# A change to a kernel

A Trainium2 kernel in raw Bass. Each change is traced through the code before it is run; then its result is given, and at the end why.

## The inputs

From the reference program:

~~~python
D_MODEL = 1024
BATCH = 1
SEQ = 256
DEPTH = 2
GRID_W = 64
N_MEM = 256
HEAD_DIM = 64
NORM_EPS = 1e-6
MEM_HEADS = 4
MEM_DIM = MEM_HEADS * HEAD_DIM
MIX_DIM = D_MODEL - MEM_DIM
NA_HEADS = MIX_DIM // HEAD_DIM
NA_WIN_H = 8
NA_WIN_W = 16
NA_QBLK_W = 16
NA_KBLK_W = NA_QBLK_W + NA_WIN_W
NA_IN = 3 * MIX_DIM + MEM_DIM
GLA_HEADS = 4
GLA_DK = MIX_DIM // 2 // GLA_HEADS
GLA_DV = MIX_DIM // GLA_HEADS
GLA_GATE_RANK = 16
GLA_TAU = 16.0
GLA_CHUNK = 64
GLA_IN = 2 * GLA_HEADS * GLA_DK + 2 * MIX_DIM + 2 * GLA_GATE_RANK + MEM_DIM
N_GROUPS = 4
EXPERTS_PER_GROUP = 8
N_EXPERTS = N_GROUPS * EXPERTS_PER_GROUP
TOP_K = 2
EXPERT_FF = 512
MOE_BLOCK = 256
N_NA_LAYERS = (DEPTH + 1) // 2
N_GLA_LAYERS = DEPTH // 2
kernel_name = "hybrid_na_gla_hmoe_encoder"
_drawn_inputs = setup_inputs
def setup_inputs(seed: int = 0) -> dict:
    key = jax.random.key(seed)
    ks = jax.random.split(key, 21)
    nrm = lambda k, shape, s: jax.random.normal(k, shape, jnp.float32) * s
    D = D_MODEL
    return {
        "x": nrm(ks[0], (BATCH, SEQ, D), 1.0),
        "mem": nrm(ks[1], (BATCH, N_MEM, D), 1.0),
        "mem_norm": 1.0 + nrm(ks[2], (D,), 0.02),
        "final_norm": 1.0 + nrm(ks[3], (D,), 0.02),
        "norm_mix": 1.0 + nrm(ks[4], (DEPTH, D), 0.02),
        "norm_ffn": 1.0 + nrm(ks[5], (DEPTH, D), 0.02),
        "w_mem_kv": nrm(ks[6], (DEPTH, D, 2 * MEM_DIM), D ** -0.5),
        "w_out": nrm(ks[7], (DEPTH, D, D), D ** -0.5),
        "na_w_in": nrm(ks[8], (N_NA_LAYERS, D, NA_IN), D ** -0.5),
        "na_rpb": nrm(ks[9], (N_NA_LAYERS, NA_HEADS, 2 * NA_WIN_H - 1, 2 * NA_WIN_W - 1), 0.1),
        "gla_w_in": nrm(ks[10], (N_GLA_LAYERS, D, GLA_IN), D ** -0.5),
        "gla_gate_up": nrm(ks[11], (N_GLA_LAYERS, 2, GLA_GATE_RANK, GLA_HEADS * GLA_DK), GLA_GATE_RANK ** -0.5),
        "gla_gate_bias": nrm(ks[12], (N_GLA_LAYERS, 2, GLA_HEADS * GLA_DK), 0.1),
        "gla_out_norm": 1.0 + nrm(ks[13], (N_GLA_LAYERS, GLA_DV), 0.02),
        "moe_w_group": nrm(ks[14], (DEPTH, D, N_GROUPS), D ** -0.5),
        "moe_b_group": nrm(ks[15], (DEPTH, N_GROUPS), 0.01),
        "moe_w_router": nrm(ks[16], (DEPTH, D, N_EXPERTS), D ** -0.5),
        "moe_b_router": nrm(ks[17], (DEPTH, N_EXPERTS), 0.01),
        "moe_w1": nrm(ks[18], (DEPTH, N_EXPERTS, D, EXPERT_FF), D ** -0.5),
        "moe_w3": nrm(ks[19], (DEPTH, N_EXPERTS, D, EXPERT_FF), D ** -0.5),
        "moe_w2": nrm(ks[20], (DEPTH, N_EXPERTS, EXPERT_FF, D), EXPERT_FF ** -0.5),
    }
def setup_inputs(seed=0):
    import zlib
    import numpy as np
    out = dict(_drawn_inputs(seed))
    spreads = {}
    factors = {'mem_norm': 8.0,
     'final_norm': 27.043,
     'moe_b_group': 29.672,
     'na_rpb': 4.206,
     'gla_gate_up': 4.6,
     'gla_gate_bias': 8.0,
     'gla_out_norm': 31.44,
     'moe_b_router': 8.0,
     'norm_ffn': 2.672}
    for name, (base, spread) in spreads.items():
        noise = np.random.default_rng([zlib.crc32(name.encode()), seed]).standard_normal(out[name].shape)
        drawn = base * np.exp(spread * noise) if base else spread * noise
        out[name] = __import__('jax').numpy.asarray(drawn.astype(out[name].dtype))
    for name, factor in factors.items():
        out[name] = (out[name] * factor).astype(out[name].dtype)
    return out
~~~

## The kernel

This version passes the check below. Parts that the changes do not touch are left out, as marked.

~~~python
from contextlib import ExitStack
import concourse.bass as bass
from concourse import mybir
F32 = mybir.dt.float32
I32 = mybir.dt.int32
U32 = mybir.dt.uint32
ALU = mybir.AluOpType
ACT = mybir.ActivationFunctionType
AX_X = mybir.AxisListType.X
P = 128
D = 1024
T = 256
TT = T // P
KC = D // P
EPS = 1e-6
GRID = 64
DH = 64
MIX = 768
NPAIR = 6
MPAIR = 2
RPB_H, RPB_W = 15, 31
NA_DR = 6
HG, DK, DV, CH = 4, 96, 192, 64
NCH = T // CH
NG, EG = 4, 8
NE = NG * EG
FF = 512
E4 = 4
CAP = 32
NQ = NE // E4
SELS = 2 * NQ + 2
FILLS = 12
SLOT = 4096
SLOTS = 11
EXTRA, EXTRA_AT, KEPT = 11, 3, 2240
XSLOTS = 8
PAIRS = NQ // 2
KV_AT, FNORM_AT = 3, 4
ORDER = ((1, 2, 3, 4, 5, 7, 8, 0, 6, 9), (3, 9, 0, 1, 2, 7, 10, 8, 6, 4, 5))
SLICED = [(0,)] + [()] * (NQ - 2) + [(2,)]
LAPS = 2 * FILLS // XSLOTS
PIECES = ((0, 512, 6, (4, 6)), (512, 256, 7, (5, 7)), (768, 256, 3, (0, 1)))
BIG = 1e30
CHOSEN = 1024.0
C_ID, C_ONE, C_TRI, C_IOTA, C_IOTAM, C_THR, C_NAM, C_MF, C_MB = 0, 128, 256, 384, 416, 448, 456, 520, 584
C_END = 648
NBANK = {0: (0, 2), 1: (4, 6), 2: (4, 6), 4: (6, 4)}
SEAM = ((4, 6), (2, 3))
KB, VB, WOB, OB, KSTB = (0, 3), (1, 3), ((0, 2), (4, 2)), (2, 0), (0, 1, 7, 6)
LGB, POSB, CNTB = (4, 6), (5, 7), 2
XS_NTH = {1: 0}
MASKS = 6
HALF, WIDE = MIX // 2, MIX // 2 + 32
HALF_D = D // 2
GAIN = {0: 0, 1: 1, 2: 5, 3: 3, 4: 6}
N1 = NPAIR + MPAIR
SMALL = 16 * 15
GATE_UPS = 16 * 8
GATES = GATE_UPS + 16
def make_consts():
    import numpy as np
    c = np.zeros((P, C_END), np.float32)
    c[:, C_ID:C_ID + P] = np.eye(P)
    c[:, C_ONE:C_ONE + P] = 1.0
    c[:, C_TRI:C_TRI + P] = np.triu(np.ones((P, P)), 1) - CHOSEN * np.eye(P)
    c[:, C_IOTA:C_IOTA + 32] = np.arange(32)
    c[:, C_IOTAM:C_IOTAM + 32] = np.arange(32) - CHOSEN
    c[:, C_THR:C_THR + 8] = CAP * (np.arange(8) + 1)
    col = GRID - 1 - np.arange(P) % GRID
    start = np.clip(col - 8, 0, GRID - 16)
    key = np.arange(GRID)
    inside = (key[None] >= start[:, None]) & (key[None] < start[:, None] + 16)
    c[:, C_NAM:C_NAM + GRID] = np.where(inside, 0.0, -BIG)
    j = np.arange(P) % CH
    i = np.arange(CH)
    c[:, C_MF:C_MF + CH] = i[None] >= j[:, None]
    c[:, C_MB:C_MB + CH] = i[None] <= j[:, None]
    return c
def build(nc, x, mem, mem_norm, final_norm, norm_mix, norm_ffn, w_mem_kv, w_out, na_w_in, na_rpb, gla_w_in,
          gla_gate_up, gla_gate_bias, gla_out_norm, moe_w_group, moe_b_group, moe_w_router, moe_b_router,
          moe_w1, moe_w3, moe_w2, consts, out):
    with ExitStack() as ctx:
        def sb(name, shape, dt=F32):
            return ctx.enter_context(nc.sbuf_tensor(name, shape, dt))
        def sem(name):
            return ctx.enter_context(nc.semaphore(name))
        ring = sb("ring", [P, SLOTS * SLOT])
        cst = sb("cst", [P, C_END])
        gcol = sb("gcol", [P, 7, KC])
        wlog = sb("wlog", [P, 2, KC, NG + NE])
        rbias = sb("rbias", [P, 2, NG + NE])
        gbias = sb("gbias", [DK, 2, HG])
        xres = sb("xres", [P, TT, D])
        xs = sb("xs", [P, TT, D])
        st = sb("st", [P, 96])
        scrap = sb("scrap", [P, 2])
        first8 = sb("first8", [P, TT, 8], U32)
        top8 = sb("top8", [P, TT, 8])
        at8 = sb("at8", [P, TT, 2])
        st_dec = sb("st_dec", [DK, 2, HG * NCH])
        nround = sb("nround", [P, 2], I32)
        roundf = sb("roundf", [P, 1])
        eps = sb("eps", [P, 1])
        work = sb("work", [P, KEPT + SLOT])
        tail = work[:, KEPT + SLOT - 2048:KEPT + SLOT]
        def cut(base, off, *dims, parts=P):
            n = 1
            for v in dims:
                n *= v
            assert off + n <= base.shape[1]
            v = base[0:parts, off:off + n]
            if len(dims) == 1:
                return v
            names = "abcde"[:len(dims)]
            return v.rearrange(f"p ({' '.join(names)}) -> p {' '.join(names)}",
                               **{names[i]: dims[i] for i in range(1, len(dims))})
        ps = ctx.enter_context(nc.psum_tensor("ps", [P, 8, 512], F32))
        ident = cst[:, C_ID:C_ID + P]
# ... lines 119 to 149 left out
        state = [[cut(work, (3 * d + i) * HG * DV, HG, DV, parts=DK) for i in range(3 - d)] for d in range(2)]
        state[1].append(cut(ring, 10 * SLOT + 2560, HG, DV, parts=DK))
        gnorm = cut(ring, 10 * SLOT + 3328, DV)
# ... lines 153 to 204 left out
        s_cst2 = sem("further_constants_in")
        s_memv = sem("memory_v_weights_in")
        s_gup0 = sem("gup_zeroed")
        s_gate = sem("gate_weights_in")
# ... lines 209 to 292 left out
        B1 = PRE0 + NQ * FILLS + 1
# ... lines 294 to 312 left out
        kv_slot = slot_of(0, KV_AT * FILLS)
# ... lines 314 to 342 left out
        fills0, there0 = expert_fills(0, NQ * FILLS + 1, PRE0)
# ... lines 344 to 350 left out
        fills1, there1 = expert_fills(1, NQ * FILLS, PRE1)
# ... lines 352 to 367 left out
        class Extra:
# ... lines 369 to 373 left out
            def used(self, pair, n):
                return pair * (2 * FILLS) + (XSLOTS + n)
# ... lines 376 to 380 left out
        def first_fill(l, g):
            return g * FILLS + (l == 0 and g >= KV_AT)
# ... lines 383 to 388 left out
        def small_loads():
            loads = [(gcol[:, 3, :], norm_mix[1].rearrange("(k p) -> p k", p=P))]
            for l in range(2):
                loads += [(gcol[:, 2 + 2 * l, :], norm_ffn[l].rearrange("(p k) -> p k", k=KC)),
# ... lines 393 to 395 left out
                          (rbias[:, l, 0:NG], moe_b_group[l:l + 1, :].to_broadcast([P, NG])),
                          (rbias[:, l, NG:NG + NE], moe_b_router[l:l + 1, :].to_broadcast([P, NE]))]
            assert SMALL == 16 * (len(loads) + 2)
            return loads
        def gate_loads():
            return [
                (gup[32 * h + 16 * d:32 * h + 16 * d + 16, d * DK:(d + 1) * DK], gla_gate_up[0, d][:, h * DK:(h + 1) * DK])
                for d in range(2) for h in range(HG)]
        block = ctx.enter_context(nc.Block())
        @block.sync
        def _(sp):
            for a in range(TT):
                sp.dma_start(mem_tokens[:, a, :], mem[0, a * P:(a + 1) * P, :]).then_inc((s_mem, ring_in[9])[a], 16)
            def free(l, n):
                slots = main[l].slots
                earlier = [i for i in range(n) if slots[i] == slots[n]]
                if earlier:
                    sp.wait_ge(ring_used, main[l].used(0, earlier[-1] + 1))
                elif (l, slots[n]) != (0, 10):
                    sp.wait_ge(*(free0, free1)[l][slots[n]])
            def load(rn, slot, l, g, f, sliced):
                w, i = f // 4, f % 4
                whole = (w1v, w3v, w2v)[w][l]
                if w in sliced:
                    dst = slot_view(slot).rearrange("p (e n) -> p e n", e=E4)
                    src = whole[:, bass.ds(g * E4, E4), i * 1024:i * 1024 + 1024]
                else:
                    dst = slot_view(slot).unsqueeze(1)
                    src = whole[:, bass.ds(g * E4 + i, 1), :]
                sp.dma_start(dst, src).then_inc(rn.ring_in[slot], 16)
            def further(l, n0):
                sp.wait_ge(rt_n, l + 1)
                lo, hi = rounds(sp, l)
                with sp.If(hi > lo):
                    sp.wait_ge(ring_used, main[l].used(0, n0))
                    with sp.Fori(lo, hi) as r:
                        with sp.Fori(0, PAIRS) as pair:
                            for s in range(2):
                                for f in range(FILLS):
                                    n = s * FILLS + f
                                    slot, _ = extra.fill(0, n)
                                    sp.wait_ge(more_used, extra.used(r * PAIRS + pair, n - XSLOTS + 1))
                                    load(extra, slot, l, pair * 2 + s, f, ())
                    sp.wait_ge(again[l], 3)
                    sp.sem_inc(sp_spare, 1)
            def experts(l):
                for g in range(NQ):
                    n0 = first_fill(l, g)
                    if g == NQ - 1:
                        further(l, n0)
                    if l == 0 and g == KV_AT:
                        free(0, n0 - 1)
                        sp.dma_start(kvw[1], rows(w_mem_kv[1], 256, 512)).then_inc(ring_in[kv_slot], 16)
                    order = [f for f in range(FILLS)]
                    if (l, g) == (1, 0):
                        order = [f for f in order if f != EXTRA_AT]
                        order.insert(EXTRA_AT + 3, EXTRA_AT)
                    for f in order:
                        if l == 0 and g == 0 and main[0].slots[f] == 7:
# ... lines 455 to 464 stand in the diff
                            dst = half_columns(slot)
                            src = w2v[l][:, g * E4:g * E4 + E4, 2 * D:4 * D].rearrange("p e (j n) -> p j e n", j=2)
                            for i in ((0,), (1, 2))[half]:
                                c0, n, _, _ = PIECES[i]
                                for j in range(2):
                                    there = ring_in[slot] if j == 1 and i != 1 else piece_in[i]
                                    sp.dma_start(dst[:, j, :, c0 - 512 * half:c0 - 512 * half + n],
                                                 src[:, j, :, c0:c0 + n]).then_inc(there, 16)
                            continue
                        load(main[l], main[l].slots[n0 + f], l, g, f, SLICED[g])
            sp.sem_inc(more_used, XSLOTS)
            for half in range(2):
                k = slice(4 * half, 4 * half + 4)
                sp.dma_start(kvw[0][:, k, 0:256], rows(w_mem_kv[0], 0, 256)[:, k, :]).then_inc(ring_in[(8, 0)[half]], 16)
            sp.dma_start(kvw[0][:, :, 256:512], rows(w_mem_kv[0], 256, 512)).then_inc(s_memv, 16)
            sp.dma_start(xres[:], x[0].rearrange("(a p) d -> p a d", p=P)).then_inc(s_x, 16)
            sp.dma_start(cst[:, 256:C_END], consts[:, 256:C_END]).then_inc(s_cst2, 16)
            sp.dma_start(mqw0, rows(win0, 3 * MIX, 3 * MIX + 256)).then_inc(ring_in[2], 16)
            sp.dma_start(vw0, rows(win0, 2 * MIX, 3 * MIX)).then_inc(ring_in[1], 16)
            for q in range(NPAIR // 2):
                for t in range(2):
                    c0 = t * MIX + q * 2 * P
                    sp.dma_start(qkw2[q][t], rows(win0, c0, c0 + 2 * P)).then_inc(ring_in[3 + q], 16)
                if q == 0:
                    for r in range(2):
                        for i in range(NA_DR):
                            src = bass.AP(tensor=na_rpb.tensor,
                                          offset=na_rpb.offset + (i + 5 - r) * RPB_W + 15 - (GRID - 1),
                                          ap=[[1, GRID], [RPB_H * RPB_W, 2 * NPAIR], [1, GRID]])
                            sp.dma_start(rpbt[64 * r:64 * r + 64, :, i, :], src).then_inc(s_rpb, 16)
            sp.dma_start(wow[0][1], wo_src[0][1]).then_inc(ring_in[6], 16)
            with nc.allow_non_contiguous_dma(reason="gains and 768 gate biases, feature on the partition"):
                for dst, src in small_loads():
                    sp.dma_start(dst, src).then_inc(s_small, 16)
                for d in range(2):
                    sp.dma_start(gbias[:, d, :], gla_gate_bias[0, d].rearrange("(h p) -> p h", p=DK)).then_inc(s_small, 16)
            sp.wait_ge(ring_used, 1)
            sp.dma_start(wow[0][0], wo_src[0][0]).then_inc(ring_in[0], 16)
            experts(0)
            def last_use(slot):
                n = max(i for i in range(len(fills0)) if fills0[i] == slot)
                return PRE0 + n + 1
            sp.wait_ge(ring_used, last_use(6))
            for half in range(2):
                k, there = slice(4 * half, 4 * half + 4), ring_in[(EXTRA, 6)[half]]
                sp.dma_start(vw1[0][:, k, 0:HALF], chunk_rows(win1, MIX, MIX + HALF)[:, k, :]).then_inc(there, 16)
                sp.dma_start(vw1[0][:, k, HALF:WIDE], chunk_rows(win1, 3 * MIX, 3 * MIX + 32)[:, k, :]).then_inc(there, 16)
            sp.wait_ge(ring_used, last_use(0))
            sp.dma_start(mqw1, chunk_rows(win1, 3 * MIX + 32, 3 * MIX + 288)).then_inc(ring_in[0], 16)
            sp.wait_ge(ring_used, max(last_use(3), last_use(9)))
            for t in range(2):
                for j in range(3):
                    slot = 3 if 3 * t + j < 4 else 9
                    for c0, w0, n in ((0, j * DK, DK), (DK, 3 * DK + 32 * j, 32)):
                        sp.dma_start(qkw1[t][j][:, :, c0:c0 + n],
                                     chunk_rows(win1, t * HG * DK + w0, t * HG * DK + w0 + n)).then_inc(ring_in[slot], 16)
            sp.wait_ge(ring_used, max(last_use(0), last_use(1), last_use(2)))
            sp.dma_start(vw1[1], chunk_rows(win1, MIX + HALF, 2 * MIX)).then_inc(ring_in[1], 16)
            for half in range(2):
                c0 = 2 * MIX + half * HALF
                sp.dma_start(gw1[half], chunk_rows(win1, c0, c0 + HALF)).then_inc(ring_in[2], 16)
            sp.wait_ge(ring_used, last_use(4))
            sp.dma_start(wow[1][1], wo_src[1][1]).then_inc(ring_in[4], 16)
            sp.wait_ge(v_mm, 1 + TT)
            sp.dma_start(wow[1][0], wo_src[1][0]).then_inc(ring_in[6], 16)
            sp.dma_start(gnorm, gla_out_norm[0:1, :].to_broadcast([P, DV])).then_inc(s_gate, 16)
            experts(1)
            sp.wait_ge(fin_first, 1)
            sp.wait_ge(fin_ready, 2)
            sp.dma_start(out[0, 0:P, :], fin[:, 0, :]).then_inc(s_out, 16)
            sp.wait_ge(s_out, 32)
        @block.gpsimd
        def _(pool):
            pool.wait_ge(s_cst2, 16)
            pool.wait_ge(s_rbc0, 2)
            pool.wait_ge(ring_used, 1)
            nc.gpsimd.tensor_tensor(memT, memT, rbc0.unsqueeze(1).to_broadcast([P, KC, T]), ALU.mult).then_inc(s_memT, 1)
            pool.wait_ge(s_rpb, 16 * 2 * NA_DR)
            rows_of = rpbt.rearrange("p h i c -> p (h i) c")
            for part in range(MASKS):
                n = 2 * NPAIR * NA_DR // MASKS
                nc.gpsimd.tensor_tensor(rows_of[:, part * n:(part + 1) * n, :], rows_of[:, part * n:(part + 1) * n, :],
                                        cst[:, C_NAM:C_NAM + GRID].unsqueeze(1).to_broadcast([P, n, GRID]),
                                        ALU.add).then_inc(s_mask, 1)
            pool.wait_ge(first.sel_ready, 1)
            nc.gpsimd.memset(gup, 0.0).then_inc(s_gup0, 1)
            pool.wait_ge(first.added, NQ * 4 + 2)
            kc = ks.rearrange("p d (n c) -> p d n c", c=CH)
            nc.gpsimd.memset(ks, 1.0).then_inc(resets, 1)
            pool.wait_ge(resets, 1)
            nc.gpsimd.memset(kc[:, 0, :, 0:1], 0.0).then_inc(resets, 1)
            nc.gpsimd.memset(kc[:, 1, :, CH - 1:CH], 0.0).then_inc(resets, 1)
        @block.tensor
        def _(pe):
            def arrived(a):
                pe.wait_ge(*a)
            def keep_warm(n, bank):
                for _ in range(n):
                    pe.matmul(ps[:, bank, :], ident, cst[:, 0:512], start=True, stop=True)
            def transpose_half(i, src, a, bank, half):
                for k in range(4 * half, 4 * half + 4):
                    feature = src[:, a, k::KC] if i < 2 else src[:, a, k * P:(k + 1) * P]
                    t = pe.transpose(ps[:, bank, (k % 4) * P:(k % 4) * P + P], feature, ident)
                return t
            def transpose_tile(i, src, a, bank):
                transpose_half(i, src, a, bank, 0)
                transpose_half(i, src, a, bank + 1, 1).then_inc(n_tr, 1)
            def transposes(i, src):
                for a in range(TT):
                    pe.wait_ge(n_xs, TT * XS_NTH[i] + a + 1)
                    transpose_tile(i, src, a, NBANK[i][a])
            def mem_k(l):
                w = kvw[0] if l == 0 else kw1
                if l == 0:
                    arrived(landed_kv0[0])
                else:
                    arrived(landed_k1)
                    pe.wait_ge(s_memT, 1)
                for k0 in (0, 4):
                    if l == 0 and k0 == 4:
                        arrived(landed_kv0[1])
                        pe.wait_ge(n_hTa, TT)
                    for m in range(MPAIR):
                        for k in range(k0, k0 + 4):
                            t = pe.matmul(ps[:, KB[l], m * T:(m + 1) * T], w[:, k, m * P:(m + 1) * P], memT[:, k, :],
                                          start=(m, k) == (0, 0), stop=(m, k) == (MPAIR - 1, KC - 1))
                t.then_inc(kv_mm, 1)
            def mem_v(l):
# ... lines 593 to 599 left out
                else:
                    slot, there = main[0].fill(0, KV_AT * FILLS)
# ... lines 602 to 821 left out
            def further(l):
                pe.wait_ge(rt_n, l + 1)
                lo, hi = rounds(pe, l)
                with pe.If(hi > lo):
                    with pe.Fori(lo, hi) as r:
                        with pe.Fori(0, PAIRS) as pair:
                            for s in range(2):
                                quad(extra, l, r * NQ + pair * 2 + s, r * NQ + pair * 2 + s, r * PAIRS + pair, s * FILLS,
# ... lines 830 to 907 left out
            pe.wait_ge(s_cst2, 16)
# ... lines 909 to 963 left out
            pe.wait_ge(s_gate, GATE_UPS)
# ... lines 965 to 994 left out
            def update(step):
                if step >= 1:
                    pe.wait_ge(u_st, 2 * step)
                for h in range(HG):
                    for d, n in ((0, step), (1, NCH - 1 - step)):
                        r = (n % 2) * 64
                        t = pe.matmul(ps[0:DK, 4 + 2 * d + h // 2, (h % 2) * DV:(h % 2 + 1) * DV],
                                      ksT[r:r + 64, d, n // 2, h, :], v1[r:r + 64, n // 2, h * DV:(h + 1) * DV],
# ... lines 1003 to 1039 left out
            def o_of(a, h, half):
                return ps[64 * half:64 * half + 64, OB[a] + h // 2, (h % 2) * DV:(h % 2 + 1) * DV]
            def intra(a, h, half):
                r = 64 * half
                return pe.matmul(o_of(a, h, half), asum[r:r + 64, h, a, :], v1[r:r + 64, a, h * DV:(h + 1) * DV],
# ... lines 1045 to 1100 left out
        def _(act_e):
# ... lines 1102 to 1123 left out
            def norm(i):
                src = norm_src(i)
                for a in range(TT):
# ... lines 1127 to 1133 left out
                    nc.scalar.activation(xs[:, a, :], src[:, a, :], ACT.Square,
# ... lines 1135 to 1143 left out
            def copy_kv(l):
# ... lines 1145 to 1151 left out
                act_e.wait_ge(ring_used, main[0].used(0, KV_AT * FILLS + 1))
# ... lines 1153 to 1159 left out
            def exps(l, n, prob, raw):
                act_e.wait_ge(at_mx, n + 1)
                for h in range(2):
                    for a in range(TT):
                        i = 2 * h + a
                        src = ps[:, 2 + h, a * T:(a + 1) * T] if raw else prob[:, h, a, :]
                        nc.scalar.activation(prob[:, h, a, :], src, ACT.Exp, bias=st[:, 40 + i:41 + i],
# ... lines 1167 to 1227 left out
            def further(l):
                act_e.wait_ge(rt_n, l + 1)
                lo, hi = rounds(act_e, l)
                with act_e.If(hi > lo):
                    with act_e.Fori(lo, hi) as r:
                        with act_e.Fori(0, PAIRS) as pair:
                            for s in range(2):
                                quad(extra, r * NQ + pair * 2 + s, r * NQ + pair * 2 + s, r * PAIRS + pair, s * FILLS,
# ... lines 1236 to 1240 left out
                        copy_kv(1)
                    if l == 1 and g == 1:
                        act_e.dma_start(fnorm[0:1, :], final_norm.rearrange("(o d) -> o d", o=1)).then_inc(s_fn, 16)
                    if l == 1 and g == FNORM_AT:
                        act_e.wait_ge(s_fn, 16 + 1)
                        for half in range(2):
                            nc.scalar.copy(fnorm[:, half * 512:half * 512 + 512], ps[:, 2 + half, :]).then_inc(s_fn, 1)
                    if g == NQ - 1:
                        further(l)
                    quad(main[l], l * NQ + g, l * (NQ - 1) + g - 1 if g else None, 0, first_fill(l, g),
                         l * NQ + g + 1, l if g == NQ - 1 else None)
            def second_halves(l):
                i = 3 + 2 * l
                for a in range(TT):
                    act_e.wait_ge(first.added, (l * NQ + NQ - 1) * 4 + 2 * l + 5 + a)
                    nc.scalar.activation(xs[:, a, 512:D], xres[:, a, 512:D], ACT.Square,
                                         accum_out=st[:, 2 * i + a:2 * i + a + 1]).then_inc(n_sq, 1)
                    act_e.wait_ge(n_sq, TT * i + a + 1)
                    act_e.wait_ge(h_sq, 6 * l + 2 + 3 + a)
                    nc.scalar.activation(st[:, 24 + 2 * i + a:25 + 2 * i + a], st[:, 2 * i + a:2 * i + a + 1], ACT.Sqrt,
                                         bias=st[:, 76 + 2 * i + a:77 + 2 * i + a], scale=1.0 / D).then_inc(n_sd, 1)
            act_e.wait_ge(s_scrap, 1)
            table(ACT.Sqrt)
            act_e.wait_ge(s_eps, 2)
            act_e.wait_ge(s_gain, 16)
            for a in range(TT):
                act_e.wait_ge(n_tr, a + 1)
                four_columns(0, a, 4, NBANK[0][a] + 1, memT)
            norm(0)
            act_e.wait_ge(s_x, 16 * 2)
            norm(1)
            copy_kv(0)
            act_e.wait_ge(mq_mm, 1)
            nc.scalar.copy(mqT0.rearrange("p m t -> p (m t)"), ps[:, 2, :]).then_inc(mq_cp, 1)
            for m in range(MPAIR):
                exps(0, m, prob0, True)
                if m == 0:
                    act_e.wait_ge(v_mm, 1)
                else:
                    act_e.wait_ge(ring_used, 3)
                nc.scalar.copy(v0[:, m, :].rearrange("p (b n) -> p b n", b=2), ps[:, 0:2, 0:384]).then_inc(v_cp, 1)
                copy_pT(0, m, pT0)
                if m == 0:
                    copy_o(0, 0, 6)
            for p in range(NPAIR):
                n = MPAIR + p
                if p % 2 == 0:
                    act_e.wait_ge(qk_mm, p // 2 + 1)
                else:
                    act_e.wait_ge(ring_used, 3 + (p + 1) // 2)
                nc.scalar.copy(by_row(qk[:, p % 2, 0, :]), by_row(ps[:, p % 2, 0:T])[:, :, ::-1]).then_inc(qk_cp, 1)
                nc.scalar.copy(qk[:, p % 2, 1, :], ps[:, p % 2, T:2 * T]).then_inc(qk_cp, 1)
                if p >= 1:
                    copy_pT(0, n - 1, pT0)
                copy_o(0, n - 1, p - 1 if p >= 1 else 7)
                exps(0, n, prob0, False)
            copy_pT(0, N1 - 1, pT0)
# ... lines 1298 to 1303 stand in the diff
                act_e.wait_ge(n_trh, 2 + a)
                four_columns(3, a, 0, SEAM[0][a], hT1)
            second_halves(0)
            act_e.wait_ge(s_tok1, 1)
            def copy_v1(half, a):
                nc.scalar.mul(v1[:, a, half * HALF:half * HALF + HALF], ps[:, a, 0:HALF], tok_v[:, a:a + 1]).then_inc(v_cp, 1)
            for a in range(TT):
                act_e.wait_ge(v_mm, 1 + a + 1)
                nc.scalar.mul(rk1[:, a, :], ps[:, a, HALF:WIDE], tok_r[:, a:a + 1]).then_inc(rk_cp, 1)
                copy_v1(0, a)
            act_e.wait_ge(rk_tr, 1)
            nc.scalar.copy(rT, ps[:, 7, 0:T]).then_inc(r_cp, 1)
            act_e.wait_ge(ring_used, B1 + 1)
            nc.scalar.copy(mqT1.rearrange("p m t -> p (m t)"), ps[:, 5, :]).then_inc(mq_cp, 1)
            act_e.wait_ge(l_na, 1)
            nc.scalar.activation(ki, ki, ACT.Exp).then_inc(l_ex, 1)
            act_e.wait_ge(l_ex, 1)
            nc.scalar.activation(ki, ki, ACT.Ln, bias=1.0).then_inc(l_ln, 1)
            def copy_qk(j):
                if j < 2:
                    act_e.wait_ge(gq_mm, j + 1)
                else:
                    act_e.wait_ge(ring_used, B1 + 3)
                for dst, src in ((slice(0, DK), slice(0, DK)), (slice(32 * j, 32 * j + 32), slice(DK, P))):
                    h = j if dst.start == 0 and dst.stop == DK else HG - 1
                    nc.scalar.mul(qT[dst, h, :], ps[src, 4 + j, 0:T], DK ** -0.5).then_inc(gq_cp, 1)
                    nc.scalar.copy(kT[dst, h, :], ps[src, 4 + j, T:2 * T]).then_inc(gq_cp, 1)
            copy_qk(0)
            copy_qk(1)
            act_e.wait_ge(d_b, 2)
            nc.scalar.activation(qs, bcum, ACT.Exp, scale=1 / 16).then_inc(e_done, 1)
            act_e.wait_ge(d_mid, 2)
            nc.scalar.activation(ki, qi, ACT.Exp, scale=-1 / 16).then_inc(e_done, 1)
            act_e.wait_ge(e_done, 2)
            nc.scalar.activation(qi, qi, ACT.Exp, scale=1 / 16).then_inc(e_done, 1)
            act_e.wait_ge(d_last, 2)
            nc.scalar.activation(ks, ks, ACT.Exp, scale=1 / 16).then_inc(e_done, 1)
            copy_qk(2)
            exps(1, N1, prob1, True)
            for a in range(TT):
                act_e.wait_ge(v_mm, 1 + TT + a + 1)
                copy_v1(1, a)
            copy_pT(1, N1, pT1)
            copy_o(1, N1, 6)
            def copy_gate(half, a):
                act_e.wait_ge(g_mm, 2 * half + a + 1)
                nc.scalar.mul(g1[:, a, half * HALF:half * HALF + HALF], ps[:, a, 0:HALF], tok_r[:, a:a + 1]).then_inc(g_cp, 1)
            def gate_sigmoid(half):
                act_e.wait_ge(g_cp, 2 * half + 2)
                nc.scalar.activation(sig1[:, :, half * HALF:half * HALF + HALF], g1[:, :, half * HALF:half * HALF + HALF],
                                     ACT.Sigmoid).then_inc(g_ex, 1)
            exps(1, N1 + 1, prob1, True)
            copy_gate(0, 0)
            copy_gate(0, 1)
            copy_pT(1, N1 + 1, pT1)
            copy_o(1, N1 + 1, 7)
            for i in range(4):
# ... lines 1361 to 1368 left out
            for a in range(TT):
# ... lines 1370 to 1373 left out
                for h in range(HG):
                    i = HG * a + h
                    nc.scalar.activation(sqj[:, i * DV:(i + 1) * DV], ps[:, OB[a] + h // 2, (h % 2) * DV:(h % 2 + 1) * DV],
# ... lines 1377 to 1396 left out
        def _(dve):
# ... lines 1398 to 1412 left out
            def columns(i, a, hdst):
                dve.wait_ge(n_tr, TT * i + a + 1)
                b, nb = NBANK[i][a], 1 if i == 0 else 2
                V.tensor_tensor(hdst[:, 0:4 * nb, a * P:(a + 1) * P],
                                ps[:, b:b + nb, :].rearrange("p b (k t) -> p (b k) t", t=P),
                                gcol[:, GAIN[i], 0:4 * nb].unsqueeze(2).to_broadcast([P, 4 * nb, P]), ALU.mult).then_inc(n_hT, 1)
            def scale_tokens(i, dst):
                for a in range(TT):
                    V.tensor_scalar(dst[:, a, :], norm_src(i)[:, a, :], tile_scale(i, a), None, ALU.mult).then_inc(n_xs, 1)
            def softmax_max(l, n, prob, raw):
                dve.wait_ge(at_sc, n + 1)
                if raw:
# ... lines 1425 to 1428 left out
                    else:
                        V.tensor_tensor(st[:, 40:44].rearrange("p (h a) -> p h a", h=2),
                                        st[:, 36:40].rearrange("p (h a) -> p h a", h=2),
                                        tok_max.unsqueeze(1).to_broadcast([P, 2, TT]), ALU.mult).then_inc(at_mx, 1)
# ... lines 1433 to 1440 left out
            def softmax_div(l, n, prob):
                dve.wait_ge(at_ex, 4 * (n + 1))
                link(V.reciprocal(st[:, 60:64], st[:, 44:48]))
                V.tensor_tensor(prob.rearrange("p h a k -> p (h a) k"), prob.rearrange("p h a k -> p (h a) k"),
                                st[:, 60:64].unsqueeze(2).to_broadcast([P, 4, T]), ALU.mult).then_inc(at_p, 1)
            def choose(l, a, rms):
# ... lines 1447 to 1455 left out
                link(V.tensor_tensor(me[:, a, :].rearrange("p (g e) -> p g e", g=NG), lge.rearrange("p (g e) -> p g e", g=NG),
                                     gpen[:, a, :].unsqueeze(2).to_broadcast([P, NG, EG]), ALU.add))
# ... lines 1458 to 1462 left out
            def place(l, a, done):
                dve.wait_ge(rt_p, 3 * l + a + 1)
                at = ps[:, POSB[l], a * NE:(a + 1) * NE]
                V.tensor_tensor(sel[:, a], iotam.unsqueeze(1).to_broadcast([P, E4, CAP]),
                                at[:, 0:E4].unsqueeze(2).to_broadcast([P, E4, CAP]), ALU.is_equal).then_inc(done, 1)
                link(V.tensor_copy(ppos[:, a, 0:NE], at))
            def add_and_route(l):
# ... lines 1470 to 1485 left out
                def half_columns_of_tile1(half, done):
                    V.tensor_tensor(hTs[l][:, 4 * half:4 * half + 4, P:2 * P],
                                    ps[:, NBANK[i][1] + half, :].rearrange("p (k t) -> p k t", t=P),
                                    gcol[:, GAIN[i], 4 * half:4 * half + 4].unsqueeze(2).to_broadcast([P, 4, P]),
# ... lines 1490 to 1505 left out
            def gates(l):
                V.tensor_tensor(t4a, lg[:, :, 0:NG], sc[:, 0, :].unsqueeze(2).to_broadcast([P, TT, NG]),
# ... lines 1508 to 1517 left out
                link(V.tensor_tensor(t32a, oh1, sc[:, 9, :].unsqueeze(2).to_broadcast([P, TT, NE]), ALU.mult))
                link(V.tensor_tensor(t32b, oh2, sc[:, 10, :].unsqueeze(2).to_broadcast([P, TT, NE]), ALU.mult))
                link(V.tensor_tensor(wtok[:, :, 0:NE], t32a, t32b, ALU.add))
            def further_rounds(l):
                link(V.tensor_tensor(cmp8, ntmp[:, 0:1].to_broadcast([P, 8]), cst[:, C_THR:C_THR + 8], ALU.is_gt))
# ... lines 1523 to 1528 left out
            def select(pos, done, g):
                V.tensor_tensor(sel, iotam.unsqueeze(1).unsqueeze(1).to_broadcast([P, TT, E4, CAP]),
                                pos[:, :, bass.ds(g * E4, E4)].unsqueeze(3).to_broadcast([P, TT, E4, CAP]),
                                ALU.is_equal).then_inc(done, 1)
            def select_w(done, g, count):
                dve.wait_ge(done, count)
                V.tensor_tensor(selw, sel, wtok[:, :, bass.ds(g * E4, E4)].unsqueeze(3).to_broadcast([P, TT, E4, CAP]),
                                ALU.mult).then_inc(done, 1)
            def quad(rn, l, c, pair, n0, g, sel_count, pos, begin=False, last=False):
                for b in range(2):
# ... lines 1539 to 1542 left out
                    V.tensor_tensor(xsel[:, 4 * b:4 * b + 4, :], ps[:, b, :].rearrange("p (k t) -> p k t", t=P),
                                    gcol[:, 2 + 2 * l, 4 * b:4 * b + 4].unsqueeze(2).to_broadcast([P, 4, P]),
# ... lines 1545 to 1574 left out
            def further(l):
                dve.wait_ge(rt_n, l + 1)
                lo, hi = rounds(dve, l)
                with dve.If(hi > lo):
                    V.tensor_copy(pposx, ppos).then_inc(again[l], 1)
                    dve.wait_ge(again[l], 1)
                    with dve.Fori(lo, hi) as r:
# ... lines 1582 to 1585 left out
                        with dve.Fori(0, PAIRS) as pair:
                            for s in range(2):
                                quad(extra, l, r * NQ + pair * 2 + s, r * PAIRS + pair, s * FILLS, pair * 2 + s,
# ... lines 1589 to 1610 left out
            V.tensor_tensor(kTm0, ps[:, KB[0], :].rearrange("p (m t) -> p m t", m=MPAIR),
                            rbc0.unsqueeze(1).to_broadcast([P, MPAIR, T]), ALU.mult).then_inc(kv_cp, 1)
# ... lines 1613 to 1617 left out
            dve.wait_ge(s_cst2, 16)
# ... lines 1619 to 1624 left out
            for a in range(TT):
                dve.wait_ge(n_tr, TT * 3 + a + 1)
                V.tensor_tensor(hT1[:, 4:KC, a * P:(a + 1) * P], ps[:, SEAM[1][a], :].rearrange("p (k t) -> p k t", t=P),
                                gcol[:, GAIN[3], 4:KC].unsqueeze(2).to_broadcast([P, 4, P]), ALU.mult).then_inc(n_hT, 1)
# ... lines 1629 to 1632 left out
            V.tensor_scalar(tok_o, tok_v, 1.0 / DV, None, ALU.mult).then_inc(s_tok1, 1)
            dve.wait_ge(z_mm, 1)
            for d in range(2):
                V.tensor_tensor(qs[:, d].rearrange("p (h t) -> p h t", t=T),
                                ps[0:DK, 0:HG, d * T:d * T + T],
                                gbias[:, d, :].unsqueeze(2).to_broadcast([DK, HG, T]), ALU.add).then_inc(z_sb, 1)
            dve.wait_ge(z_sb, 2)
            V.scalar_tensor_tensor(ki, qs, -1.0, qs, ALU.mult, ALU.min).then_inc(l_na, 1)
            dve.wait_ge(l_ln, 1)
            link(V.scalar_tensor_tensor(qi, qs, 0.0, ki, ALU.min, ALU.subtract))
            dve.wait_ge(resets, 3)
            V.tensor_tensor_scan(bcum[:, 0], ks[:, 0], qi[:, 0], 0.0, ALU.mult, ALU.add).then_inc(d_b, 1)
            V.tensor_tensor_scan(bcum[:, 1][:, ::-1], ks[:, 1][:, ::-1], qi[:, 1][:, ::-1], 0.0, ALU.mult, ALU.add).then_inc(d_b, 1)
            dve.wait_ge(d_b, 2)
            def chunked(t, d):
                return t[:, d].rearrange("p (n c) -> p n c", c=CH)
            MID, LAST = (CH // 2 - 1, CH // 2), (CH - 1, 0)
            for d in range(2):
                b = chunked(bcum, d)
                V.tensor_tensor(chunked(qi, d), b, b[:, :, MID[d]:MID[d] + 1].to_broadcast([DK, HG * NCH, CH]),
                                ALU.subtract).then_inc(d_mid, 1)
            for d in range(2):
                b = chunked(bcum, d)
                V.tensor_tensor(chunked(ks, d), b[:, :, LAST[d]:LAST[d] + 1].to_broadcast([DK, HG * NCH, CH]), b,
                                ALU.subtract).then_inc(d_last, 1)
            softmax_max(1, N1, prob1, True)
            dve.wait_ge(gq_cp, 4 * 3)
            def times(e, by, exps_done, s):
                dve.wait_ge(e_done, exps_done)
                for d in range(2):
                    V.tensor_tensor(e[:, d], e[:, d], by.rearrange("p h t -> p (h t)"), ALU.mult).then_inc(s, 1)
            times(ki, kT, 2, k_in)
            times(ks, kT, 4, k_st)
            softmax_div(1, N1, prob1)
            for d in range(2):
                link(V.tensor_copy(st_dec[:, d, :].unsqueeze(2), chunked(qs, d)[:, :, LAST[d]:LAST[d] + 1]))
            times(qi, qT, 3, q_in)
            softmax_max(1, N1 + 1, prob1, True)
            times(qs, qT, 1, q_st)
            softmax_div(1, N1 + 1, prob1)
            dve.wait_ge(at_o, N1 + 2)
            for d in range(2):
                dve.wait_ge(a_mm, d + 1)
                link(V.tensor_tensor(amask[:, d].rearrange("p h a c -> p (h a) c"),
                                     ps[:, 2 + d, :].rearrange("p (h c) -> p h c", c=CH),
                                     cst[:, (C_MF, C_MB)[d]:(C_MF, C_MB)[d] + CH].unsqueeze(1).to_broadcast([P, HG * TT, CH]),
                                     ALU.mult))
            V.tensor_tensor(asum, amask[:, 0], amask[:, 1], ALU.add).then_inc(a_cp, 1)
            def new_state(i):
                step, d = i // 2, i % 2
                n = step if d == 0 else NCH - 1 - step
                dve.wait_ge(u_mm, i + 1)
                u = ps[0:DK, 4 + 2 * d:6 + 2 * d, 0:2 * DV].rearrange("p b (h v) -> p b h v", h=2)
                if step == 0:
                    V.tensor_copy(state[d][step].rearrange("p (b h) v -> p b h v", h=2), u).then_inc(u_st, 1)
                    return
                dve.wait_ge(u_st, i - 1)
                for h in range(HG):
                    ins = V.scalar_tensor_tensor(state[d][step][:, h, :], state[d][step - 1][:, h, :],
                                                 st_dec[:, d, h * NCH + n:h * NCH + n + 1], u[:, h // 2, h % 2, :],
                                                 ALU.mult, ALU.add)
                ins.then_inc(u_st, 1)
            def gate(half):
                dve.wait_ge(g_ex, half + 1)
                dve.wait_ge(s_gate, GATES)
                c = slice(half * HALF, half * HALF + HALF)
                for a in range(TT):
                    link(V.scalar_tensor_tensor(g1[:, a, c], g1[:, a, c], tok_r[:, a:a + 1], sig1[:, a, c], ALU.mult, ALU.mult))
                rows_of = g1[:, :, c].rearrange("p a (h v) -> p a h v", v=DV)
                link(V.tensor_tensor(rows_of, rows_of,
                                     gnorm.unsqueeze(1).unsqueeze(1).to_broadcast([P, TT, 2, DV]), ALU.mult))
            new_state(0)
            new_state(1)
            gate(0)
            for i in range(2, 6):
                new_state(i)
            gate(1)
            for a in range(TT):
                dve.wait_ge(o_sq, HG * (a + 1))
                V.tensor_scalar(st[:, 72 + HG * a:76 + HG * a], st[:, 64 + HG * a:68 + HG * a], tok_o[:, a:a + 1], EPS,
                                ALU.mult, ALU.add).then_inc(o_var, 1)
                dve.wait_ge(o_sd, a + 1)
                link(V.reciprocal(st[:, 88 + HG * a:92 + HG * a], st[:, 80 + HG * a:84 + HG * a]))
                o = ps[:, OB[a]:OB[a] + 2, 0:2 * DV].rearrange("p b (h v) -> p b h v", h=2)
                r = st[:, 88 + HG * a:88 + HG * a + HG].rearrange("p (b h) -> p b h", h=2)
                link(V.tensor_tensor(sig1[:, a].rearrange("p (b h v) -> p b h v", b=2, h=2), o,
                                     r.unsqueeze(3).to_broadcast([P, 2, 2, DV]), ALU.mult))
                V.tensor_tensor(g1[:, a, :], g1[:, a, :], sig1[:, a, :], ALU.mult).then_inc(o_mix, 1)
            add_and_route(1)
            experts(1)
            for a in range(TT):
                dve.wait_ge(n_sd, TT * 5 + a + 1)
                r = st[:, 58 + a:59 + a]
                V.reciprocal(r, st[:, 34 + a:35 + a]).then_inc(fin_ready, 1)
                dve.wait_ge(fin_ready, 2 * a + 1)
                V.scalar_tensor_tensor(fin[:, a, 512:D], xres[:, a, 512:D], r, fnorm[:, 512:D],
                                       ALU.mult, ALU.mult).then_inc(fin_ready, 1)
def kernel(**inputs):
    import numpy as np
    import concourse.bacc as bacc
    from concourse.bass_utils import run_bass_kernel_spmd as run
    nc = bacc.Bacc("TRN2", target_bir_lowering=False, num_devices=1, dynamic_dma_scratch_size=1024)
    arrays, args = {}, []
    data = dict(inputs)
    data["consts"] = make_consts()
    for name in NAMES:
        a = np.ascontiguousarray(data[name])
        arrays[f"in_{name}"] = a
        args.append(nc.dram_tensor(f"in_{name}", a.shape, mybir.dt.from_np(a.dtype), kind="ExternalInput").ap())
    o = nc.dram_tensor("out_0", (1, T, D), F32, kind="ExternalOutput").ap()
    build(nc, *args, o)
    r = run(nc, [arrays], core_ids=[0])
    return r.results[0]["out_0"]
NAMES = ["x", "mem", "mem_norm", "final_norm", "norm_mix", "norm_ffn", "w_mem_kv", "w_out", "na_w_in", "na_rpb",
         "gla_w_in", "gla_gate_up", "gla_gate_bias", "gla_out_norm", "moe_w_group", "moe_b_group", "moe_w_router",
         "moe_b_router", "moe_w1", "moe_w3", "moe_w2", "consts"]
~~~

## The check

Each version is built for the chip and then run in the instruction-level simulator with its race detector on. The run must end, and the outputs must be finite and agree with the reference within bounds. A version can fail by a data race, a semaphore race, a deadlock, NaN or inf, wrong values, a read of memory that it has not written, or a refusal by the build. The simulator fills memory that was never written with NaN and refuses most reads of bytes that still belong to an earlier tile.

## Change 1, to the kernel above

~~~diff
--- before.py
+++ after.py
@@ -455,10 +455,6 @@
                             sp.wait_ge(at_tr, N1)
                             sp.wait_ge(s_memT, 1)
                             sp.dma_start(kw1, rows(w_mem_kv[1], 0, 256)).then_inc(ring_in[EXTRA], 16)
-                        if l == 0 and g == 0 and f == FILLS - 1:
-                            sp.wait_ge(s_gup0, 1)
-                            for dst, src in gate_loads():
-                                sp.dma_start(dst, src).then_inc(s_gate, 16)
                         free(l, n0 + f)
                         if g == NQ - 1 and f >= FILLS - 2:
                             slot, half = main[l].slots[n0 + f], f - (FILLS - 2)
@@ -1298,6 +1294,9 @@
             copy_o(0, N1 - 1, NPAIR - 1)
             table(ACT.Sqrt)
             norm(2)
+            act_e.wait_ge(s_gup0, 1)
+            for dst, src in gate_loads():
+                act_e.dma_start(dst, src).then_inc(s_gate, 16)
             route(0)
             experts(0)
             for a in range(TT):
~~~

### Trace

1. Hunk 1 removes from the SP stream, at `l == 0 and g == 0 and f == FILLS - 1`, the wait `s_gup0 >= 1` and the eight `gate_loads()` DMAs into `gup`, each adding 16 to `s_gate`. Hunk 2 puts the same wait and the same eight DMAs on the ACT queue, after `norm(2)` and before `route(0)`. No shape, bank, address or total changes.

2. Are the moved DMAs legal on ACT? The kernel already issues `act_e.dma_start(fnorm[0:1, :], ...)`. The eight copies are plain fp32 from DRAM to SBUF, 16 partitions by 96 elements, with no cast. `gate_loads` is defined at build level, so ACT can call it. This is closed by `def gate_loads()`, which stands ahead of `nc.Block()`.

3. Is `gup` zeroed before the loads? Pool does `memset(gup, 0.0).then_inc(s_gup0, 1)` and ACT waits for 1 before its first DMA. The destinations are partitions 32h+16d to 32h+16d+15, with columns d*96 to d*96+95. For h=0, d=0 they are rows 0-15; for h=3, d=1 they are rows 112-127. They are mutually disjoint, so the eight writes need no order among themselves.

4. Did an SP fill rely on the removed wait? Fill 11 of quad 0 still calls `free(l, n0 + f)`, which waits on `ring_used` or on the slot's own free entry. The storage behind `gup` is declared in lines left out, so an indirect reliance cannot be checked; nothing printed shows one.

5. Can ACT hang at the new wait? Pool reaches the memset after `first.sel_ready >= 1`. DVE's `place(l, a, done)` produces the first selection after `rt_p >= 1`, and that comes from PE after the choice of experts. ACT now performs `route(0)` only after `s_gup0`. If the first selection needed something from `route(0)`, ACT, DVE and Pool would form a cycle. `norm(2)` is already issued ahead of the wait. The hidden-state products visible in `columns` and `half_columns_of_tile1` are DVE work. The printed part of `gates` prepares differences and weights, apart from `place`. The body of `route` and the caller's order are left out, so the cycle stays possible but is not shown.

6. Who else increments `s_gate`? SP, after `sp.wait_ge(v_mm, 1 + TT)`, issues `sp.dma_start(gnorm, ...).then_inc(s_gate, 16)`. The constants are `GATE_UPS = 16 * 8` = 128 and `GATES` = 144. PE waits for 128, while DVE's `gate` waits for 144. DVE's wait counts all nine DMAs, so any finishing order satisfies it correctly. PE's wait counts only eight of nine.

7. Can the ninth arrive among PE's eight? `v_mm >= 3` marks the two first-half V products. ACT then copies `rk1`, PE transposes it, and ACT makes `rT`, which the gate product uses along with `gup`. So SP may issue `gnorm` before the gate product. No printed wait holds `gnorm` until PE has passed `s_gate >= 128`. With seven gate loads landed the count is 112; `gnorm` makes it 128 while one `gup` block is still in flight.

8. Does any earlier wait show that all eight are complete? ACT's later instructions prove only that the DMAs were issued. SP sees `v_mm`, and the printed chain behind it contains no wait on `s_gate`. Issue long before does not give completion.

9. What changed against the earlier arrangement? Before, all nine increments came from SP's one queue in program order: eight, then `gnorm`. Now eight come from ACT's queue and one from SP's. The Trainium skill on DMA queues says that completion is not FIFO even per issuing engine, and that two DMAs sharing a semaphore can satisfy a count meant for the first. On silicon the shared queue alone was therefore no guarantee in the old form either. The passing check implies that the detector accepted that single-queue sequence; with two queues even that common sequence is gone.

10. What would the damage be? PE would read a `gup` block still zero or in flight, which is also a data race. The primary defect is that different increments can satisfy the threshold of 128. Actual timing would probably land the early gate loads first, so values could be right; a race detector does not rely on that timing.

11. The forecast is a semaphore race on `s_gate`, at PE's wait for `GATE_UPS`, between ACT's eight increments and SP's `gnorm` increment. A deadlock through the unseen `route(0)` ranks second, since it would be met earlier but rests on omitted lines. Legality and zeroing of `gup` are in order.

Verdict before the run: it fails with a semaphore race (chance of passing: 15 in 100).

### Result

The version failed with a semaphore race.

~~~text
SemaphoreRace: PE (I-3041) waits for semaphore $110 gate_weights_in >= 128, which can be met by Activation (I-5085) (incremented it to 16), Activation (I-5086) (incremented it to 32), Activation (I-5087) (incremented it to 48), Activation (I-5088) (incremented it to 64), Activation (I-5089) (incremented it to 80), Activation (I-5090) (incremented it to 96), Activation (I-5091) (incremented it to 112), Activation (I-5092) (incremented it to 128) and also by Activation (I-5086) (incremented it to 32), Activation (I-5087) (incremented it to 48), Activation (I-5088) (incremented it to 64), Activation (I-5089) (incremented it to 80), Activation (I-5090) (incremented it to 96), Activation (I-5091) (incremented it to 112), Activation (I-5092) (incremented it to 128), SP (I-511) (incremented it to 144): on hardware the wait may pass after either.
~~~

## Trying a fix

Steps 6 and 7 found this: the second set in the message drops ACT's I-5085 and adds SP's I-511, the `gnorm` load, so 7 * 16 + 16 = 128. The repair here orders that increment after all eight gate increments, which one SP wait for `GATE_UPS` supplies.

~~~diff
--- before.py
+++ after.py
@@ -524,4 +524,5 @@
             sp.wait_ge(v_mm, 1 + TT)
             sp.dma_start(wow[1][0], wo_src[1][0]).then_inc(ring_in[6], 16)
+            sp.wait_ge(s_gate, GATE_UPS)
             sp.dma_start(gnorm, gla_out_norm[0:1, :].to_broadcast([P, DV])).then_inc(s_gate, 16)
             experts(1)
~~~

Before `gnorm` is issued only ACT's eight DMAs can raise `s_gate`, so SP's wait for 128 needs them all and PE's wait can no longer count `gnorm`. DVE's 144 keeps its total. ACT issues its loads before `route(0)`, ahead of the products behind `v_mm >= 3`, so no cycle is expected. The remaining risk is a left-out reuse of memory that leaned on SP's old wait for `s_gup0`. Chance of passing: 86 in 100.

The patched version passed the check.

The run confirms that with SP's wait for `GATE_UPS` ahead of `gnorm` the race is gone, and that this wait and ACT's wait on `s_gup0` end in the simulator; the patched version was not run on a chip. It is a cure: all nine increments keep their totals. It gives up some freedom, since SP's `gnorm` load and the `experts(1)` loads behind it now wait for ACT's gate loads.

## Why change 1 failed

A wait must not be satisfiable by an increment meant for a later load; an uncounted increment is safe when it is ordered after the wait or after the increments that the wait counted. The message shows that PE's wait for 128 broke the rule: seven of ACT's increments and SP's `gnorm` increment could meet it. Before the change all nine DMAs came from SP's queue in program order, and the checker accepted them. The Trainium skill's DMA page says completion is not FIFO per issuing engine, so that order alone was no guarantee on a chip.

The trace in hindsight. The forecast of the trace was right, and steps 6 and 7 decided it. Step 7's chain from `rk1` through `rT` to the gate product rested partly on left-out PE lines; it matters, because SP's wait on `v_mm` would hold `gnorm` back if PE's wait on `s_gate` came before those V products, and the message confirms that it does not. Step 9's reading of why the earlier version was accepted is an inference about the checker. Step 5's doubt about a cycle through `route(0)` is settled for the simulator: the patched version keeps ACT's wait on `s_gup0` and ends. Step 4's doubt about storage under `gup` also brought no report in that version.

To carry over. When DMAs share a semaphore, and again when some of them move to another issuing engine, total every increment on it and check each wait below that total: unless the remaining DMA's increment is ordered after that wait or after the increments that the wait counts, it can stand in for one still in flight.
